# Re-cutting where the tail of the first expert's first-layer weights is staged before the MoE sweep, with the loads, waits and matmul operands that go with it

A Trainium2 kernel in raw Bass, reviewed for correctness before it was run.

## The reference

~~~python
import math
import jax
import jax.numpy as jnp
from jax import lax
import numpy as np
D_MODEL = 1024
BATCH = 1
SEQ = 256
DEPTH = 1
CHUNK = 64
Q_BLOCK = 128
A_HEADS = 8
A_HEAD_DIM = 64
A_WIDTH = A_HEADS * A_HEAD_DIM
IDX_HEADS = 8
IDX_DIM = 64
IDX_TOPK_MAX = 256
B_HEADS = 4
B_QK_DIM = 64
B_V_DIM = 128
B_QK_WIDTH = B_HEADS * B_QK_DIM
B_WIDTH = B_HEADS * B_V_DIM
MIX_WIDTH = A_WIDTH + B_WIDTH
IN_WIDTH = 3 * A_WIDTH + IDX_HEADS * IDX_DIM + IDX_DIM + IDX_HEADS + 2 * B_QK_WIDTH + 2 * B_WIDTH
REL_BUCKETS = 32
REL_MAX_DIST = 128
N_EXPERTS = 32
TOP_K = 4
D_FF = 1024
SWIGLU_LIMIT = 7.0
SWIGLU_ALPHA = 1.702
ROPE_BASE = 10000.0
RMS_EPS = 1e-5
LN_EPS = 1e-6
kernel_name = "hybrid_dsa_retention_moe_block"
def rms_norm(x, gain):
    xf = x.astype(jnp.float32)
    y = xf * lax.rsqrt(jnp.mean(xf * xf, axis=-1, keepdims=True) + RMS_EPS)
    return (y * gain.astype(jnp.float32)).astype(x.dtype)
def layer_norm(x, gain, bias):
    xf = x.astype(jnp.float32)
    mu = jnp.mean(xf, axis=-1, keepdims=True)
    var = jnp.mean(jnp.square(xf - mu), axis=-1, keepdims=True)
    y = (xf - mu) * lax.rsqrt(var + LN_EPS)
    return (y * gain.astype(jnp.float32) + bias.astype(jnp.float32)).astype(x.dtype)
def t5_bucket(rel):
    nb = REL_BUCKETS // 2
    max_exact = nb // 2
    ret = jnp.where(rel > 0, nb, 0)
    n = jnp.abs(rel)
    nf = jnp.maximum(n, 1).astype(jnp.float32)
    large = max_exact + (jnp.log(nf / max_exact) / math.log(REL_MAX_DIST / max_exact)
                         * (nb - max_exact)).astype(jnp.int32)
    large = jnp.minimum(large, nb - 1)
    return ret + jnp.where(n < max_exact, n, large)
def rotary(x, pos):
    half = x.shape[-1] // 2
    inv = 1.0 / (ROPE_BASE ** jnp.linspace(0.0, 1.0, half, dtype=jnp.float32))
    ang = pos.astype(jnp.float32)[:, None] * inv[None, :]
    cos = jnp.cos(ang)[None, :, None, :]
    sin = jnp.sin(ang)[None, :, None, :]
    xf = x.astype(jnp.float32)
    x1, x2 = xf[..., :half], xf[..., half:]
    return jnp.concatenate([x1 * cos - x2 * sin, x2 * cos + x1 * sin], axis=-1).astype(x.dtype)
def dsa_attention(q, k, v, q_idx, k_idx, w_idx, rel_bias, topk):
    bsz, s, h, dh = q.shape
    nb = s // Q_BLOCK
    key_pos = jnp.arange(s, dtype=jnp.int32)
    scale = dh ** -0.5
    def blockify(a):
        return a.reshape(bsz, nb, Q_BLOCK, *a.shape[2:]).swapaxes(0, 1)
    def one_block(args):
        blk, qb, qib, wb = args
        q_pos = blk * Q_BLOCK + jnp.arange(Q_BLOCK, dtype=jnp.int32)
        limit = (q_pos // CHUNK + 1) * CHUNK
        admissible = key_pos[None, :] < limit[:, None]
        dots = jnp.einsum('bqhd,bsd->bqhs', qib, k_idx, preferred_element_type=jnp.float32)
        score = jnp.einsum('bqhs,bqh->bqs', jax.nn.relu(dots), wb.astype(jnp.float32))
        score = jnp.where(admissible[None], score, -jnp.inf)
        _, idx = lax.top_k(score, topk)
        valid = idx < limit[None, :, None]
        k_sel = jax.vmap(lambda kb, ib: kb[ib])(k, idx)
        v_sel = jax.vmap(lambda vb, ib: vb[ib])(v, idx)
        logits = jnp.einsum('bqhd,bqkhd->bhqk', qb, k_sel,
                            preferred_element_type=jnp.float32) * scale
        bias = rel_bias.astype(jnp.float32)[t5_bucket(idx - q_pos[None, :, None])]
        logits = logits + jnp.transpose(bias, (0, 3, 1, 2))
        logits = jnp.where(valid[:, None], logits, -jnp.inf)
        p = jax.nn.softmax(logits, axis=-1).astype(v.dtype)
        return jnp.einsum('bhqk,bqkhd->bqhd', p, v_sel)
    out = lax.map(one_block, (jnp.arange(nb, dtype=jnp.int32), blockify(q),
                              blockify(q_idx), blockify(w_idx)))
    return out.swapaxes(0, 1).reshape(bsz, s, h, dh)
def retention(q, k, v):
    bsz, s, h, dk = q.shape
    dv = v.shape[-1]
    nc = s // CHUNK
    f32 = jnp.float32
    log_g = jnp.log(1.0 - 2.0 ** (-5.0 - jnp.arange(h, dtype=f32)))
    n = jnp.arange(CHUNK, dtype=f32)
    diff = n[:, None] - n[None, :]
    decay = jnp.where(diff >= 0, jnp.exp(log_g[:, None, None] * jnp.maximum(diff, 0.0)), 0.0)
    zeta = jnp.exp(log_g[:, None] * (CHUNK - 1.0 - n)[None, :])
    xi = jnp.exp(log_g[:, None] * (n + 1.0)[None, :])
    chunk_decay = jnp.exp(log_g * CHUNK)
    qc = q.reshape(bsz, nc, CHUNK, h, dk).astype(f32)
    kc = k.reshape(bsz, nc, CHUNK, h, dk).astype(f32) * (dk ** -0.5)
    vc = v.reshape(bsz, nc, CHUNK, h, dv).astype(f32)
    scores = jnp.einsum('bcnhd,bcmhd->bchnm', qc, kc) * decay[None, None]
    intra = jnp.einsum('bchnm,bcmhe->bcnhe', scores, vc)
    kv = jnp.einsum('bcmhd,hm,bcmhe->cbhde', kc, zeta, vc)
    def step(state, kv_c):
        return chunk_decay[None, :, None, None] * state + kv_c, state
    _, prev = lax.scan(step, jnp.zeros((bsz, h, dk, dv), f32), kv)
    cross = jnp.einsum('bcnhd,cbhde,hn->bcnhe', qc, prev, xi)
    return (intra + cross).reshape(bsz, s, h, dv)
def moe_ffn(h, w_router, b_router, w1, b1, w2, b2):
    logits = (jnp.einsum('bsd,de->bse', h, w_router) + b_router).astype(jnp.float32)
    top_val, top_idx = lax.top_k(logits, TOP_K)
    gates = jax.nn.softmax(top_val, axis=-1)
    combine = jnp.sum(jax.nn.one_hot(top_idx, N_EXPERTS, dtype=jnp.float32)
                      * gates[..., None], axis=-2).astype(h.dtype)
    out = jnp.zeros(h.shape, h.dtype)
    for e in range(N_EXPERTS):
        z = jnp.einsum('bsd,df->bsf', h, w1[e]) + b1[e]
        glu = jnp.minimum(z[..., 0::2], SWIGLU_LIMIT)
        lin = jnp.clip(z[..., 1::2], -SWIGLU_LIMIT, SWIGLU_LIMIT)
        act = glu * jax.nn.sigmoid(SWIGLU_ALPHA * glu) * (lin + 1.0)
        out = out + combine[..., e:e + 1] * (jnp.einsum('bsf,fd->bsd', act, w2[e]) + b2[e])
    return out
def setup_inputs(seed: int = 0) -> dict:
    key = jax.random.key(seed)
    ks = jax.random.split(key, 16)
    f32 = jnp.float32
    def nrm(k, shape, scale):
        return jax.random.normal(k, shape, f32) * scale
    return {
        "x": nrm(ks[0], (BATCH, SEQ, D_MODEL), 1.0),
        "norm1_gain": 1.0 + nrm(ks[1], (DEPTH, D_MODEL), 0.02),
        "w_in": nrm(ks[2], (DEPTH, D_MODEL, IN_WIDTH), D_MODEL ** -0.5),
        "rel_bias": nrm(ks[3], (REL_BUCKETS, A_HEADS), 0.5),
        "idx_k_ln_gain": 1.0 + nrm(ks[4], (DEPTH, IDX_DIM), 0.02),
        "idx_k_ln_bias": nrm(ks[5], (DEPTH, IDX_DIM), 0.02),
        "ret_gn_gain": 1.0 + nrm(ks[6], (DEPTH, B_WIDTH), 0.02),
        "w_out": nrm(ks[7], (DEPTH, MIX_WIDTH, D_MODEL), MIX_WIDTH ** -0.5),
        "norm2_gain": 1.0 + nrm(ks[8], (DEPTH, D_MODEL), 0.02),
        "w_router": nrm(ks[9], (DEPTH, D_MODEL, N_EXPERTS), D_MODEL ** -0.5),
        "b_router": nrm(ks[10], (DEPTH, N_EXPERTS), 0.01),
        "w_mlp1": nrm(ks[11], (DEPTH, N_EXPERTS, D_MODEL, 2 * D_FF), D_MODEL ** -0.5),
        "b_mlp1": nrm(ks[12], (DEPTH, N_EXPERTS, 2 * D_FF), 0.01),
        "w_mlp2": nrm(ks[13], (DEPTH, N_EXPERTS, D_FF, D_MODEL), D_FF ** -0.5),
        "b_mlp2": nrm(ks[14], (DEPTH, N_EXPERTS, D_MODEL), 0.01),
        "final_gain": 1.0 + nrm(ks[15], (D_MODEL,), 0.02),
    }
def reference(x, norm1_gain, w_in, rel_bias, idx_k_ln_gain, idx_k_ln_bias, ret_gn_gain,
              w_out, norm2_gain, w_router, b_router, w_mlp1, b_mlp1, w_mlp2, b_mlp2,
              final_gain):
    bsz, s, _ = x.shape
    topk = min(IDX_TOPK_MAX, s // 4)
    pos = jnp.arange(s, dtype=jnp.int32)
    sizes = (A_WIDTH, A_WIDTH, A_WIDTH, IDX_HEADS * IDX_DIM, IDX_DIM, IDX_HEADS,
             B_QK_WIDTH, B_QK_WIDTH, B_WIDTH, B_WIDTH)
    cuts = np.cumsum(sizes)[:-1].tolist()
    idx_w_scale = (IDX_HEADS ** -0.5) * (IDX_DIM ** -0.5)
    for layer in range(DEPTH):
        h = rms_norm(x, norm1_gain[layer])
        proj = jnp.einsum('bsd,dn->bsn', h, w_in[layer])
        q_a, k_a, v_a, q_i, k_i, w_i, q_b, k_b, v_b, g_b = jnp.split(proj, cuts, axis=-1)
        q_a = q_a.reshape(bsz, s, A_HEADS, A_HEAD_DIM)
        k_a = k_a.reshape(bsz, s, A_HEADS, A_HEAD_DIM)
        v_a = v_a.reshape(bsz, s, A_HEADS, A_HEAD_DIM)
        q_i = q_i.reshape(bsz, s, IDX_HEADS, IDX_DIM)
        k_i = layer_norm(k_i, idx_k_ln_gain[layer], idx_k_ln_bias[layer])
        w_i = w_i * idx_w_scale
        out_a = dsa_attention(q_a, k_a, v_a, q_i, k_i, w_i, rel_bias, topk)
        out_a = out_a.reshape(bsz, s, A_WIDTH)
        q_b = rotary(q_b.reshape(bsz, s, B_HEADS, B_QK_DIM), pos)
        k_b = rotary(k_b.reshape(bsz, s, B_HEADS, B_QK_DIM), pos)
        v_b = v_b.reshape(bsz, s, B_HEADS, B_V_DIM)
        y_b = retention(q_b, k_b, v_b)
        mu = jnp.mean(y_b, axis=-1, keepdims=True)
        var = jnp.mean(jnp.square(y_b - mu), axis=-1, keepdims=True)
        y_b = ((y_b - mu) * lax.rsqrt(var + LN_EPS)).reshape(bsz, s, B_WIDTH)
        y_b = (y_b * ret_gn_gain[layer].astype(jnp.float32)).astype(x.dtype)
        out_b = jax.nn.silu(g_b) * y_b
        mixed = jnp.concatenate([out_a, out_b], axis=-1)
        x = x + jnp.einsum('bsm,md->bsd', mixed, w_out[layer])
        h2 = rms_norm(x, norm2_gain[layer])
        x = x + moe_ffn(h2, w_router[layer], b_router[layer], w_mlp1[layer],
                        b_mlp1[layer], w_mlp2[layer], b_mlp2[layer])
    return rms_norm(x, final_gain)
_drawn_inputs = setup_inputs
def setup_inputs(seed=0):
    import zlib
    import numpy as np
    out = dict(_drawn_inputs(seed))
    spreads = {}
    factors = {'b_mlp1': 8.0, 'b_mlp2': 8.0, 'final_gain': 2.863}
    for name, (base, spread) in spreads.items():
        noise = np.random.default_rng([zlib.crc32(name.encode()), seed]).standard_normal(out[name].shape)
        drawn = base * np.exp(spread * noise) if base else spread * noise
        out[name] = jnp.asarray(drawn.astype(out[name].dtype))
    for name, factor in factors.items():
        out[name] = (out[name] * factor).astype(out[name].dtype)
    return out
~~~

## The kernel before

This version passed the check below.

Parts that the change does not touch are left out, as marked.

~~~python
import numpy as np
import concourse.bass as bass
from concourse import mybir
from contextlib import ExitStack
F32 = mybir.dt.float32
BF16 = mybir.dt.bfloat16
I32 = mybir.dt.int32
ALU = mybir.AluOpType
ACT = mybir.ActivationFunctionType
AX = mybir.AxisListType
P = 128
D = 1024
S = 256
TT = S // P
KD = D // P
CH = 64
AH, DH = 8, 64
BH, BV = 4, 128
TOPK_KEYS = 64
NE, TOPK, FF = 32, 4, 1024
SLOTS = 64
HALVES = 14
WHOLE = (15, 29)
SWEEPS = S // SLOTS
KW = P + S
RMS_EPS, LN_EPS = 1e-5, 1e-6
IDX_SCALE = (8 ** -0.5) * (64 ** -0.5)
NEG = -3.0e38
TAKEN = -3.3e38
MASKED = -1.0e30
FAR = 1024.0
REL = 384
# ... lines 33 to 36 left out
def constants():
# ... lines 38 to 50 left out
    slot = np.tile(np.arange(SLOTS, dtype=np.float32) + FAR, (P, 1))
# ... lines 52 to 56 left out
def hybrid_block(nc, x, norm1_gain, w_in, rel_bias, idx_k_ln_gain, idx_k_ln_bias, ret_gn_gain, w_out,
# ... lines 58 to 60 left out
    with ctx:
        def sb(name, shape, dt=F32):
            return ctx.enter_context(nc.sbuf_tensor(name, shape, dt))
        def sem(name):
            return ctx.enter_context(nc.semaphore(name))
        w1r = sb("w1r", [P, 16, 2048])
        w2r = sb("w2r", [P, 4, 2048])
        acc = sb("acc", [P, TT, D])
        hx = sb("hx", [P, 2048])
        arena = sb("arena", [P, 5888])
        bias3 = sb("bias3", [96, 2048], BF16)
# ... lines 72 to 84 left out
        def carve(region, at, shape):
            n = int(np.prod(shape))
            v = region[:, at:at + n]
            if len(shape) == 2:
# ... lines 89 to 92 left out
        w2flat = w2r[:, :, :].rearrange("p a b -> p (a b)")
        low = w1r[:, 8:12, :].rearrange("p a b -> p (a b)")
        high = w1r[:, 12:16, :].rearrange("p a b -> p (a b)")
        win = [w1r[:, 2 * i:2 * i + 2, :].rearrange("p a (k n) -> p (a k) n", k=4) for i in range(4)]
        hT = carve(hx, 0, [KD, S])
        xcos, xsin = carve(w2flat, 0, [TT, 512]), carve(w2flat, 1024, [TT, 512])
        qiT = carve(w2flat, 2048, [4, S])
# ... lines 100 to 124 left out
        L = carve(arena, 2048, [AH, KW])
# ... lines 126 to 131 left out
        x2T = carve(arena, 3840, [KD, S])
        w1_extra = carve(arena, 3840, [2048])
        x2n = carve(arena, 2304, [512])
        wr = carve(arena, 2816, [KD, NE])
        behind, ones = carve(arena, 3072, [P]), carve(arena, 3200, [P])
        half_extra = carve(arena, 2304, [1024])
        lg, lw = carve(arena, 3328, [TT, 40]), carve(arena, 3408, [TT, 40])
        chosen, ex = carve(arena, 3488, [TT, NE]), carve(arena, 3552, [TT, NE])
# ... lines 140 to 154 left out
        actT_last = carve(arena, 1792, [4, P])
        fgb = w1r[:, 8, 0:1024]
        res = w1r[:, 9:10, :].rearrange("p a (t d) -> p (a t) d", t=TT)
        ps = ctx.enter_context(nc.psum_tensor("ps", [P, 8, 512], F32))
        x_in = [sem(f"x_in{t}") for t in range(TT)]; cols_sb = sem("cols_sb"); small_in = sem("small_in"); tables_in = sem("tables_in"); gain_in = sem("gain_in"); rot_in = sem("rot_in")
        wki_in = sem("wki_in"); dec_in = sem("dec_in"); late_in = sem("late_in"); sums_scaled = sem("sums_scaled"); rank_in = sem("rank_in"); wr_in = sem("wr_in"); late_consts = sem("late_consts")
        win_in = [sem(f"win_in{i}") for i in range(4)]
        wout_in = sem("wout_in"); w2_whole = sem("w2_whole")
        relT_out = sem("relT_out"); relb_in = sem("relb_in")
        bias_in = sem("bias_in"); b2_in = sem("b2_in"); gates_ready = sem("gates_ready"); bias_part = sem("bias_part"); bias_left = sem("bias_left"); pool_chain = sem("pool_chain")
# ... lines 165 to 189 left out
        dve_chain = sem("dve_chain")
        w1_in = [sem(f"w1_in{i}") for i in range(8)]
        w2_in = [sem(f"w2_in{i}") for i in range(2)]
        w1_half = [sem(f"w1_half{i}") for i in range(4)]
# ... lines 194 to 205 left out
        def z_bank(base, e):
            return 2 if isinstance(base, int) and isinstance(e, int) and e == 1 else 4
        block = ctx.enter_context(nc.Block())
        x_v = x[0].rearrange("(t p) d -> p t d", p=P)
        win_v = w_in[0].rearrange("(k p) n -> p k n", p=P)
        w1_v = w_mlp1[0].rearrange("e (c p i a) f -> e c i p (a f)", c=2, p=P, i=2)
        w1_c = w_mlp1[0].rearrange("e (c p j) f -> e c p (j f)", c=2, p=P)
        w2_v = w_mlp2[0].rearrange("e (p c j) d -> e c p (j d)", c=2, p=P)
        w2_p = w_mlp2[0].rearrange("e (p j) d -> e p (j d)", p=P)
        C_QI, C_QKB, C_VB, C_GB, C_QA, C_KA, C_VA = range(7)
        QKB_BANKS, VB_BANKS, GB_BANKS = (0, 1, 2, 3), (4, 5, 6, 7), (3, 2, 0, 1)
        SUMS = {C_QKB: 3, C_VB: 7, C_GB: 11}
        CHUNK_COL = (1536, 2120, 2632, 3144, 0, 512, 1024)
        @block.sync
        def _(sp):
            def load_win(c):
                if c >= 4:
                    sp.wait_ge(proj_done, c - 2)
                sp.dma_start(win[c % 4], win_v[:, :, CHUNK_COL[c]:CHUNK_COL[c] + 512]).then_inc(win_in[c % 4], 16)
            def load_w1(e, i, pair):
                sp.dma_start(w1r[:, 2 * pair:2 * pair + 2, :].rearrange("p a f -> p (a f)"), w1_v[e, i // 2, i % 2]).then_inc(w1_in[pair], 16)
            def load_w2(e, c):
                sp.dma_start(w2r[:, 2 * c:2 * c + 2, :].rearrange("p a f -> p (a f)"), w2_v[e, c]).then_inc(w2_in[c], 16)
            sp.dma_start(acc[:, 0, :], x_v[:, 0]).then_inc(x_in[0], 16)
            sp.dma_start(acc[:, 1, :], x_v[:, 1]).then_inc(x_in[1], 16)
            sp.dma_start(wki, win_v[:, :, 2048:2120]).then_inc(wki_in, 16)
            for k, landed in ((0, win_in[C_QI]), (4, win_rest)):
                sp.dma_start(win[C_QI][:, k:k + 4, :], win_v[:, k:k + 4, CHUNK_COL[C_QI]:CHUNK_COL[C_QI] + 512]).then_inc(landed, 16)
            sp.dma_start(bsrc[0:32, :], b_mlp1[0]).then_inc(bias_in, 16)
            load_win(1)
            load_win(2)
            sp.dma_start(dec, c_dec.rearrange("p (h n) -> p h n", h=BH)).then_inc(dec_in, 16)
            load_win(3)
            for c in range(4, 7):
                load_win(c)
            for i in range(4):
                sp.dma_start(b2f[32 * i:32 * i + 32, :], b_mlp2[0][:, 512 * (i % 2):512 * (i % 2) + 512]).then_inc(b2_in, 16)
            sp.wait_ge(proj_done, 5)
            load_w1(2, 3, 3)
            sp.wait_ge(proj_done, 6)
            load_w1(0, 0, 0)
            sp.wait_ge(L_ready, 4)
            sp.wait_ge(qkbT_tr, 2)
            sp.wait_ge(row_mm, 1)
            for c in range(2):
                load_w2(0, c)
            sp.wait_ge(proj_done, 7)
            load_w1(0, 1, 1)
            sp.wait_ge(mixB_sb, 2)
            sp.dma_start(wout[:, 4:8], w_out[0].rearrange("(k p) n -> p k n", p=P)[:, 4:8]).then_inc(wout_in, 16)
            sp.dma_start(wout[:, 0:4], w_out[0].rearrange("(k p) n -> p k n", p=P)[:, 0:4]).then_inc(wout_in, 16)
            sp.wait_ge(log_mm, 4)
            load_w1(1, 2, 6)
            sp.wait_ge(proj_done, 8)
            sp.dma_start(w1r[:, 4:6, :].rearrange("p a f -> p (a f)")[:, 0:3072], w1_v[0, 1, 0, :, 0:3072]).then_inc(w1_in[2], 16)
            sp.dma_start(hx[:, :], w1_v[0, 1, 1, :, 0:2048]).then_inc(w1_in[3], 16)
            sp.wait_ge(half_mm, 1)
            load_w1(1, 1, 5)
            sp.wait_ge(p_tr, AH)
            sp.dma_start(behind, c_rank[:, 0:P]).then_inc(rank_in, 16)
            sp.dma_start(ones, c_rank[:, P:2 * P]).then_inc(rank_in, 16)
            sp.dma_start(wr, w_router[0].rearrange("(k p) e -> p k e", p=P)).then_inc(wr_in, 16)
            sp.wait_ge(pv_done, 4)
            load_w1(1, 3, 7)
            sp.dma_start(w1r[:, 5, 1024:2048], w1_v[2, 1, 0, :, 3072:4096]).then_inc(dec_in, 16)
            sp.wait_ge(out_mm, 4)
            load_w1(1, 0, 4)
            sp.wait_ge(route_mm, 2)
            sp.dma_start(w1_extra, w1_v[0, 1, 1, :, 2048:4096]).then_inc(w1_in[3], 16)
            sp.wait_ge(rank_mm, 2)
            sp.dma_start(half_extra, w1_v[0, 1, 0, :, 3072:4096]).then_inc(rank_in, 16)
            def next_half(base, e, par, h):
                sp.wait_ge(w1_used, 8 * base + (8 * (e - 2) + 4 * h + 4))
                at = 8 * par + 4 * h
                sp.dma_start(w1r[:, at:at + 4, :].rearrange("p a f -> p (a f)"), w1_c[e, h]).then_inc(w1_half[2 * par + h], 16)
            def next_two(base, e, par, h, second):
                for i, landed in enumerate((w1_half[2 * par + h], second)):
                    sp.wait_ge(w1_used, 8 * base + (8 * (e - 2) + 4 * h + 2 * i + 2))
                    at = 8 * par + 4 * h + 2 * i
                    sp.dma_start(w1r[:, at:at + 2, :].rearrange("p a f -> p (a f)"), w1_v[e, h, i]).then_inc(landed, 16)
            def next_w1(base, e, par, pairs=range(4)):
                for i in pairs:
                    sp.wait_ge(w1_used, 8 * base + (8 * (e - 2) + 2 * i + 2))
                    load_w1(e, i, 4 * par + i)
            def next_pairs(base, e, par):
                for i in range(4):
                    sp.wait_ge(w1_used, 8 * base + (8 * (e - 2) + 2 * i + 2))
                    at = 8 * par + 2 * i
                    sp.dma_start(w1r[:, at:at + 2, :].rearrange("p a f -> p (a f)"), w1_v[e, i // 2, i % 2]).then_inc(w1_half[2 * par + i // 2], 16)
            def next_w2_rows(base, e):
                for k in range(4):
                    sp.wait_ge(w2_used, 4 * base + (4 * (e - 1) + k + 1))
                    sp.dma_start(w2r[:, k, :], w2_v[e, k // 2, :, 2048 * (k % 2):2048 * (k % 2) + 2048]).then_inc(w2_in[k // 2], 16)
            def next_w2(base, e):
                for c in range(2):
                    sp.wait_ge(w2_used, 4 * base + (4 * (e - 1) + 2 * c + 2))
                    load_w2(e, c)
            def next_w2_whole(base, e):
                sp.wait_ge(w2_used, 4 * base + (4 * (e - 1) + 4))
                sp.dma_start(w2r[:, :, :].rearrange("p a f -> p (a f)"), w2_p[e]).then_inc(w2_whole, 16)
            def last_w2(base):
                for e, at in ((NE - 2, 0), (NE - 1, 4)):
                    for k in range(4):
                        sp.wait_ge(w1_used, 8 * base + 8 * (NE - 2) + at + k + 1)
                        if at + k < 7:
                            sp.dma_start(w1r[:, at + k, :], w2_v[e, k // 2, :, 2048 * (k % 2):2048 * (k % 2) + 2048]).then_inc(w2_last[at + k], 16)
                        else:
                            sp.dma_start(w1r[:, 7, 0:1024], w2_v[e, 1, :, 2048:3072]).then_inc(w2_last[7], 16)
                            sp.dma_start(w1r[:, 7, 1024:2048], w2_v[e, 1, :, 3072:4096]).then_inc(w2_last[8], 16)
            def rest_of_sweep(base):
                def ahead(e, x, par, load=next_w2):
# ... lines 317 to 323 left out
                def by_row(e, par, rows):
                    for k in rows:
                        pair = 4 * par + k // 2
                        sp.wait_ge(w1_used, 8 * base + 8 * (e - 2) + k + 1)
                        sp.dma_start(w1r[:, 8 * par + k, :], w1_v[e, k // 4, k // 2 % 2, :, 2048 * (k % 2):2048 * (k % 2) + 2048]).then_inc((w1_early, w1_in[pair])[k % 2], 16)
                by_row(2, 0, range(5 if isinstance(base, int) else 6))
                if isinstance(base, int):
                    sp.wait_ge(w1_used, 6)
                    sp.dma_start(w1r[:, 5, 0:1024], w1_v[2, 1, 0, :, 2048:3072]).then_inc(w1_in[2], 16)
                    sp.wait_ge(w1_used, 7)
                    sp.dma_start(hx[:, :], w1_v[3, 1, 1, :, 2048:4096]).then_inc(w1_early, 16)
                    by_row(3, 1, range(6))
                    sp.wait_ge(w1_used, 15)
                    sp.dma_start(w1r[:, 14, :], w1_v[3, 1, 1, :, 0:2048]).then_inc(w1_in[7], 16)
                else:
                    next_w1(base, 2, 0, range(3, 4))
                    by_row(3, 1, range(6))
# ... lines 341 to 359 left out
                next_w2_whole(base, NE - 5)
                next_two(base, NE - 3, 1, 0, w1_in[0])
                next_half(base, NE - 3, 1, 1)
                next_w2_whole(base, NE - 4)
                next_half(base, NE - 2, 0, 0)
                next_two(base, NE - 2, 0, 1, w1_in[1])
                next_w1(base, NE - 1, 1)
                for c, at, rows, landed in ((0, 0, 2, w2_in[0]), (1, 2, 1, w2_in[1]), (1, 3, 1, w2_whole)):
# ... lines 368 to 428 left out
        def _(act):
# ... lines 430 to 544 left out
            def sigmoid(base, e):
                act.wait_ge(glu_ready, base + e + 1)
                if not (isinstance(e, int) and e == 0 and isinstance(base, int)):
                    act.wait_ge(act_ready, base + e)
                nc.scalar.activation(sig, glu, ACT.Sigmoid, scale=1.702).then_inc(sig_ready, 1)
# ... lines 550 to 568 left out
            def step(base, hb, m, par, first=False, last=False):
                e = 2 * m + par
                if not (first and par == 0):
                    sigmoid(base, e - 1)
                take_hg(base, e + 1)
                if not (first and par == 0):
                    take_act(base, e - 1)
                if par == 1 and first and isinstance(base, int):
                    take_gateT()
                if par == 1:
                    take_gT(hb, m)
                if not (first and par == 0) and not last:
                    take_y(base, e - 1, 1 - par)
            def final(base, hb):
# ... lines 583 to 593 left out
            def sweep(base, hb, start=False):
                if not start:
                    take_hg(base, 0)
                step(base, hb, 0, 0, first=True)
# ... lines 598 to 624 left out
        def _(dve):
# ... lines 626 to 678 left out
            for t in range(TT):
                for which in range(2):
                    ins = v.tensor_scalar(rot[:, which, t, :], rot[:, which, t, :], st[:, 6 + t:7 + t], None, ALU.mult)
                ins.then_inc(sums_scaled, 1)
            def weight_sums(c, parts=range(4)):
                w, (t2, t3, t4) = win[c], wsum[c - C_QKB]
                b11, b12, b21, b22 = (w[:, k:k + 4, n:n + 256] for k in (0, 4) for n in (0, 256))
                dve.wait_ge(win_in[c], 16)
                for j in parts:
                    to, a, b = ((t3, b22, b12), (b12, b12, b11), (t2, b22, b12), (t4, t2, b21))[j]
                    v.tensor_tensor(to, a, b, ALU.subtract).then_inc(sums_scaled, 1)
# ... lines 690 to 712 left out
            for h in range(AH):
                dve.wait_ge(idx_relu, h // 2 + 1)
                hot = relu[:, (h // 2) % 2, h % 2, :]
                for t, (a, b) in enumerate(((0, P), (P, KW))):
                    w = kiw[:, t, 64 + h:65 + h]
                    if h == 0:
                        ins = v.tensor_scalar(score[:, a:b], hot[:, a:b], w, None, ALU.mult)
                    else:
                        ins = v.scalar_tensor_tensor(score[:, a:b], hot[:, a:b], w, score[:, a:b], ALU.mult, ALU.add)
                ins.then_inc(idx_added, 1)
# ... lines 723 to 728 left out
            for r in range(TOPK_KEYS // 8):
                src = score if r == 0 else left
                v.max(st[:, 36:44], src[:, 0:P]).then_inc(dve_chain, 1)
                v.max(st[:, 44:52], src[:, P:KW]).then_inc(dve_chain, 1)
# ... lines 733 to 887 left out
            def one_hot(base, e, par, free=True):
                if free:
                    dve.wait_ge(hg_tr, base + e - 1)
                    dve.wait_ge(w1_used, 8 * base + 8 * (e - 1))
                if not (isinstance(e, int) and e == 1 and isinstance(base, int)):
                    v.tensor_scalar(sel_z[:, par, :], pick[0:96, bass.ds(e, 1)].to_broadcast((96, SLOTS)), 1.0, None, ALU.mult)
                for t in range(TT):
# ... lines 895 to 935 left out
            def step(base, hb, m, par, first=False, residual=False):
                e = 2 * m + par
                one_hot(base, e + 1, 1 - par, free=not (first and par == 0))
                if not (first and par == 0):
                    swiglu(base, e - 1, z_bank(base, e - 1), free=not (first and par == 1))
                if residual:
                    base_sum(0)
# ... lines 943 to 945 left out
                if par == 1:
                    gated_one_hot(base, hb, e + 1, m + 1, 0)
                else:
                    gated_one_hot(base, hb, e + 1, m, 1)
            def take_y_half(base, e, par, bank):
# ... lines 951 to 961 left out
            def sweep(base, hb, start=False):
                if start:
                    gates()
                    dve.wait_ge(late_consts, 1)
                else:
                    one_hot(base, 0, 0, free=False)
                if start:
                    take_first_hgT()
                else:
                    take_hgT(base, 0, 0)
                step(base, hb, 0, 0, first=True)
# ... lines 973 to 1010 left out
        def _(pe):
# ... lines 1012 to 1064 left out
            ins.then_inc(kiT_tr, 1)
            halves = (slice(0, 64), slice(64, 128))
            def index_scores(j):
                b = 4 + 2 * (j % 2)
# ... lines 1069 to 1073 left out
                if j >= 2:
                    pe.wait_ge(idx_relu, j - 1)
                for i, rows in enumerate(halves):
                    mm(ps[:, b + i, 0:P], qiT[rows, j, 0:P], kiT[rows, 0:P], start=True, stop=True)
                for i, rows in enumerate(halves):
                    ins = mm(ps[:, b + i, P:KW], qiT[rows, j, P:S], kiT[rows, :], start=True, stop=True)
                ins.then_inc(idx_mm, 1)
            def seven(c, banks, between=None, ready=None):
# ... lines 1082 to 1085 left out
                for i, (a, b, made) in enumerate(((a11, b11, 0), (a12, b21, 0), (s3, t3, 1), (s1, b12, 2), (s2, t2, 3), (a22, t4, 4), (s4, b22, 4))):
                    if made:
                        pe.wait_ge(sums_scaled, SUMS[c] + made)
                    if ready is not None and i % 2 == 0 and ready[i // 2] is not None:
                        pe.wait_ge(*ready[i // 2])
                    for k in range(4):
                        ins = mm(ps[:, banks[i // 2], 256 * (i % 2):256 * (i % 2) + 256], a[:, k, :], b[:, k, :], start=(k == 0), stop=(k == 3))
                    ins.then_inc(products if i < 6 else proj_done, 1)
                    if between is not None and i in between:
                        index_scores(between.index(i))
            pe.wait_ge(kiw_sb, 2)
# ... lines 1097 to 1113 left out
            for g in range(2):
                for i, rows in enumerate(halves):
                    mm(ps[:, 4 + 2 * g + i, 0:S], kbT[rows, g, 0:P], qbT[rows, g, :], start=True, stop=True)
                for i, rows in enumerate(halves):
                    ins = mm(ps[:, 4 + 2 * g + i, S:KW], kbT[rows, g, P:S], qbT[rows, g, P:S], start=True, stop=True)
                ins.then_inc(ret_s, 1)
# ... lines 1120 to 1136 left out
            def logits(j):
# ... lines 1138 to 1142 left out
                if j >= 2:
                    pe.wait_ge(log_sb, 2 * j - 2)
                for i, rows in enumerate(halves):
                    mm(ps[:, b + i, 0:P], qaT[rows, j, 0:P], kaT[rows, j, 0:P], start=True, stop=True)
                for i, rows in enumerate(halves):
                    ins = mm(ps[:, b + i, P:KW], qaT[rows, j, P:S], kaT[rows, j, :], start=True, stop=True)
                ins.then_inc(log_mm, 1)
# ... lines 1150 to 1157 left out
            ins.then_inc(proj_done, 1)
            pe.wait_ge(wout_in, 32)
            for t in range(TT):
                if t == 1:
# ... lines 1162 to 1166 left out
            def values(g):
                pe.wait_ge(pT_act, g + 1)
                pe.wait_ge(pT_dve, g + 1)
                if g >= 2:
                    pe.wait_ge(mixA_sb, g - 1)
                for i, rows in enumerate(halves):
                    h = 2 * g + i
                    mm(ps[rows, 6 + g % 2, 0:S], va[:, 0, DH * h:DH * h + DH], pT[:, h % 4, 0:S], start=True, stop=False)
                for i, rows in enumerate(halves):
                    h = 2 * g + i
                    ins = mm(ps[rows, 6 + g % 2, P:S], va[:, 1, DH * h:DH * h + DH], pT[:, h % 4, S:KW], start=False, stop=True)
# ... lines 1178 to 1231 left out
            def z_bias(base, e, par, free=True):
                if free:
                    pe.wait_ge(z_read, base + e)
                for n in range(2):
                    for c in range(2):
                        cols_z = bias3[:, 1024 * n:1024 * n + 1024].rearrange("p (q s) -> p q s", s=16)[:, :, 8 * c:8 * c + 8]
                        mm(ps[64 * c:64 * c + 64, z_bank(base, e) + n, :], sel_z[:, par, :], cols_z, start=True, stop=False)
            project(0, 0)
            project(0, 1)
# ... lines 1241 to 1247 left out
            x2_T(1, 0)
            project(1, 1, range(3, 4))
            route(1, range(0, 4))
            last_x2_T(0)
            pe.wait_ge(rank_in, 32)
            pe.wait_ge(chosen_ready, 1)
            mm(ps[:, 6, 64:64 + NE], behind, chosen[:, 0, :], start=True, stop=True).then_inc(rank_mm, 1)
            last_x2_T(1)
            route(1, range(4, 8))
            gather_first(0)
            mm(ps[:, 6, 64 + NE:64 + 2 * NE], ones, chosen[:, 0, :], start=True, stop=False)
            pe.wait_ge(chosen_ready, 2)
            mm(ps[:, 6, 64 + NE:64 + 2 * NE], behind, chosen[:, 1, :], start=False, stop=True).then_inc(rank_mm, 1)
            pe.wait_ge(bias_part, 3)
            pe.wait_ge(late_consts, 2)
            z_bias(0, 0, 0, free=False)
            gather_first(1).then_inc(first_made, 1)
            z_bias(0, 1, 1, free=False)
            for i in range(2):
                pe.wait_ge(first_copied, i + 1)
                if i == 1:
                    pe.wait_ge(late_consts, 3)
                for j in (2 * i, 2 * i + 1):
                    ins = nc.tensor.transpose(ps[:, 7 - i, P * j:P * j + P], hg[:, P * j:P * j + P], ident)
                ins.then_inc((first_made, hg_tr)[i], 1)
            keep_busy(1, 0)
            def gather(base, e, par):
                pe.wait_ge(p_ready, base + e)
                for t in range(TT):
                    for c in range(2):
                        ins = mm(ps[64 * c:64 * c + 64, 7, :], onehotP[:, par, t, :], acc[:, t, 512 * c:512 * c + 512],
                                 start=(t == 0), stop=(t == TT - 1))
                ins.then_inc(gathered, 1)
            def gather_T(base, e):
                pe.wait_ge(hg_sb, base + e)
                for j in range(4):
                    ins = nc.tensor.transpose(ps[:, 7, P * j:P * j + P], hg[:, P * j:P * j + P], ident)
                ins.then_inc(hg_tr, 1)
            def z_rows(base, e, lap, k, par, halves, early=None, row=None, second=None, right=None):
                if second is not None and k == second[0]:
                    pe.wait_ge(w1_in[second[1]], 16 * second[2])
                if halves and k % 4 == 0:
                    pe.wait_ge(w1_half[2 * par + k // 4], 16 * lap)
                if not halves and k % 2 == 0:
                    pe.wait_ge(w1_in[4 * par + k // 2], 16 * lap + ((32 if row is not None else 16) if par == 0 and k == 6 else 0) + (second[3] if second is not None and k < 4 else 0))
                if early is not None:
                    pe.wait_ge(w1_early, 16 * early)
                for n in range(2):
                    for c in range(2):
                        cols_z = (right if n == 1 and right is not None else (w1r[:, 8 * par + k, :] if row is None else row)[:, 1024 * n:1024 * n + 1024]).rearrange("p (q s) -> p q s", s=16)[:, :, 8 * c:8 * c + 8]
                        ins = mm(ps[64 * c:64 * c + 64, z_bank(base, e) + n, :], hgT[:, par, k % 4, 64 * (k // 4):64 * (k // 4) + 64],
                                 cols_z, start=False, stop=(k == 7))
                ins.then_inc(w1_used, 1)
            def act_T(base, e, lin=lin):
                pe.wait_ge(act_ready, base + e + 1)
                pe.wait_ge(hgT_sb, base + hgT_until(e))
                for j in range(4):
                    ins = nc.tensor.transpose(ps[:, 7, P * j:P * j + P], lin[:, P * j:P * j + P], ident)
                ins.then_inc(act_tr, 1)
            def hgT_until(e):
                return min(e + 3, NE) if isinstance(e, int) else e + 3
            def down(base, wb, e, par, free=True, ks=range(8), whole=None, odd=None):
                pe.wait_ge(actT_sb, base + e + 1)
                if free:
                    pe.wait_ge(y_sb, base + e)
                for k in ks:
                    if whole is None and k % 4 == 0:
                        pe.wait_ge(w2_in[k // 4], 16 * wb + 16 * (e + 1) + (0 if isinstance(e, int) and e == 0 else 16))
                    if whole is not None and k == 0:
                        pe.wait_ge(w2_whole, 16 * whole)
                    if odd is not None and k == 6:
                        pe.wait_ge(w2_whole, 16 * odd)
                    for c in range(2):
                        at = 64 * (par ^ c)
                        col = 1024 * (k % 2) + 512 * c
                        ins = mm(ps[at:at + 64, 6, :], actT[:, k % 4, 64 * (k // 4):64 * (k // 4) + 64],
                                 w2r[:, k // 2, col:col + 512], start=(k == 0), stop=(k == 7))
                    if k % 2 == 1:
                        ins.then_inc(w2_used, 1)
            def down_late(par, row, act, ks, landed, hb, bank):
                for k in ks:
                    if k in landed:
                        pe.wait_ge(w2_last[landed[k]], hb + 16)
                    for c in range(2):
                        at = 64 * (par ^ c)
                        col = 1024 * (k % 2) + 512 * c
                        ins = mm(ps[at:at + 64, bank, :], act[:, k % 4, 64 * (k // 4):64 * (k // 4) + 64],
                                 w1r[:, row + k // 2, col:col + 512], start=(k == 0), stop=(k == 7))
                    if k % 2 == 1:
                        ins.then_inc(w2_used, 1)
# ... lines 1338 to 1342 left out
            def scatter(base, hb, j, t):
                if t == 0:
                    pe.wait_ge(y_sb, base + 2 * j + 2)
                    pe.wait_ge(gT_sb, hb + j + 1)
                if isinstance(base, int) and isinstance(j, int) and j == 0:
                    pe.wait_ge(based, t + 1)
                    pe.wait_ge(b2_in, 64)
# ... lines 1350 to 1368 left out
                        ins = nc.tensor.transpose(ps[:, 7, S * which + P * t:S * which + P * t + P], gated[:, t, which, :], ident)
                ins.then_inc(gT_tr, 1)
            def step(base, hb, wb, rb, m, par, first=False, last=False, whole=False):
                e = 2 * m + par
                halves = not (isinstance(m, int) and m < 2)
                if halves:
                    lap = rb * (HALVES - par + 2 - par) + m + (0 if par == 1 or (isinstance(m, int) and m == 2) else 1)
                else:
                    lap = rb * (2 + par) + m + 1
                head = first and par == 0
                second = {(14, 1): (2, 0, rb * 3 + 3, 0), (15, 0): (6, 1, rb * 3 + 3, 0), (0, 0): (8, 0, 0, 16 * rb), (1, 0): (8, 0, 0, 16 * rb)}.get((m, par)) if isinstance(m, int) else None
                if head and isinstance(base, int):
                    pe.wait_ge(hgT_part, 1)
                else:
                    if not (first and isinstance(base, int)):
                        z_bias(base, e, par, free=not first or par == 1)
                    pe.wait_ge(hgT_sb, base + e + 1)
                z_rows(base, e, lap, 0, par, halves, second=second, early=6 * rb + 7 if isinstance(m, int) and (m, par) == (1, 0) else None)
                z_rows(base, e, lap, 1, par, halves, second=second)
                if par == 0 and not first:
                    pe.wait_ge(gT_sb, hb + m)
                if not head:
                    gather(base, e + 1, 1 - par)
                if head and isinstance(base, int):
                    pe.wait_ge(hgT_sb, base + e + 1)
                z_rows(base, e, lap, 2, par, halves, second=second)
                if isinstance(base, int) and isinstance(m, int) and (m, par) == (1, 0):
                    pe.wait_ge(first_copied, 3)
                    for t in range(TT):
                        open_sum(t)
                if par == 1 and not first:
                    scatter(base, hb, m - 1, 0)
                z_rows(base, e, lap, 3, par, halves, second=second)
                if not head:
                    gather_T(base, e + 1)
                z_rows(base, e, lap, 4, par, halves, second=second)
                if par == 1 and not first:
                    scatter(base, hb, m - 1, 1)
                if isinstance(base, int) and isinstance(m, int) and (m, par) == (0, 0):
                    pe.wait_ge(rank_in, 48)
                if isinstance(base, int) and isinstance(m, int) and (m, par) == (1, 0):
                    pe.wait_ge(dec_in, 32)
                z_rows(base, e, lap, 5, par, halves, second=second, right=half_extra if head and isinstance(base, int) else None)
                if not head:
                    act_T(base, e - 1)
                if head:
                    gather(base, e + 1, 1 - par)
                z_rows(base, e, lap, 6, par, halves, second=second, row=hx if head and isinstance(base, int) else None)
                if par == 1 and first and isinstance(base, int):
                    gate_T()
                if par == 1:
                    gates_T(base, hb, m)
                if head:
                    gather_T(base, e + 1)
                z_rows(base, e, lap, 7, par, halves, second=second, row=w1_extra if head and isinstance(base, int) else hx if isinstance(base, int) and isinstance(m, int) and (m, par) == (1, 1) else None)
                if last:
                    pe.wait_ge(y_sb, base + e - 1)
                    pe.wait_ge(gT_sb, hb + m)
                    for t in range(TT):
                        add_expert(t, 0, gT)
                if not head and not last:
                    down(base, wb, e - 1, 1 - par, free=not (first and par == 1), whole=rb * 15 + (e - WHOLE[0]) if whole else None)
            def final(base, hb, wb, rb):
                e, lap = NE - 1, rb * 3 + 3
                z_bias(base, e, 1)
                pe.wait_ge(hgT_sb, base + e + 1)
                for k in range(5):
                    z_rows(base, e, lap, k, 1, False)
                act_T(base, e - 1)
                for k in range(5, 7):
                    z_rows(base, e, lap, k, 1, False)
                gates_T(base, hb, NE // 2 - 1)
                z_rows(base, e, lap, 7, 1, False)
                down(base, wb, e - 2, 1, odd=rb * 15 + 15)
                pe.wait_ge(gT_sb, hb + NE // 2)
                act_T(base, e, lin_last)
                pe.wait_ge(z_read, base + e + 1)
                down_late(0, 0, actT_30, range(4), {0: 0, 2: 1}, hb, 4)
                pe.wait_ge(y_sb, base + e - 1)
                pe.wait_ge(y_dve, 3 * rb + 1)
                add_expert(0, 1, gT)
                down_late(0, 0, actT_30, range(4, 6), {4: 2}, hb, 4)
                add_expert(1, 1, gT)
                down_late(0, 0, actT_30, range(6, 8), {6: 3}, hb, 4)
                pe.wait_ge(actT_sb, base + e + 1)
                down_late(1, 4, actT_last, range(2), {0: 4}, hb, 5)
                pe.wait_ge(y_sb, base + e)
                pe.wait_ge(y_dve, 3 * rb + 2)
                add_expert(0, 0, gT_last)
                down_late(1, 4, actT_last, range(2, 8), {2: 5, 4: 6, 6: 7, 7: 8}, hb, 5)
                add_expert(1, 0, gT_last).then_inc(part_sum, 1)
                pe.wait_ge(y_sb, base + e + 1)
                pe.wait_ge(y_dve, 3 * rb + 3)
# ... lines 1462 to 1464 left out
            def sweep(base, hb, wb, rb, start=False):
                if not start:
                    gather(base, 0, 0)
                    gather_T(base, 0)
# ... lines 1469 to 1491 left out
_INS = ["x", "norm1_gain", "w_in", "rel_bias", "idx_k_ln_gain", "idx_k_ln_bias", "ret_gn_gain", "w_out",
        "norm2_gain", "w_router", "b_router", "w_mlp1", "b_mlp1", "w_mlp2", "b_mlp2", "final_gain"]
def kernel(**inputs):
# ... lines 1495 to 1499 left out
    for name, a in named:
        arrays[name] = a
        args.append(nc.dram_tensor(name, a.shape, mybir.dt.from_np(a.dtype), kind="ExternalInput").ap())
    args.append(nc.dram_tensor("out", (1, S, D), F32, kind="ExternalOutput").ap())
    args.append(nc.dram_tensor("rel_table", (AH, P, REL), F32, kind="Internal").ap())
# ... lines 1505 to 1508 left out
~~~

## The change

The right half of k=5 and the row blocks k=6 and k=7 of expert 0's first weight matrix are staged in the spare regions `hx`, `w1_extra` and `half_extra`. The change re-cuts those pieces so that the space which frees earliest holds the columns used earliest, and the space which frees last, `half_extra`, holds the last half block. The tensor engine then waits for the latest transfer only at k=7 rather than at k=5. `z_rows` takes a pair of half-row operands, `parts`, in place of the single `right` override.

~~~diff
--- before.py
+++ after.py
@@ -257,9 +257,10 @@
             sp.wait_ge(log_mm, 4)
             load_w1(1, 2, 6)
             sp.wait_ge(proj_done, 8)
             sp.dma_start(w1r[:, 4:6, :].rearrange("p a f -> p (a f)")[:, 0:3072], w1_v[0, 1, 0, :, 0:3072]).then_inc(w1_in[2], 16)
-            sp.dma_start(hx[:, :], w1_v[0, 1, 1, :, 0:2048]).then_inc(w1_in[3], 16)
+            sp.dma_start(hx[:, 0:1024], w1_v[0, 1, 0, :, 3072:4096]).then_inc(wout_in, 16)
+            sp.dma_start(hx[:, 1024:2048], w1_v[0, 1, 1, :, 0:1024]).then_inc(w1_in[3], 16)
             sp.wait_ge(half_mm, 1)
             load_w1(1, 1, 5)
             sp.wait_ge(p_tr, AH)
             sp.dma_start(behind, c_rank[:, 0:P]).then_inc(rank_in, 16)
@@ -270,11 +271,11 @@
             sp.dma_start(w1r[:, 5, 1024:2048], w1_v[2, 1, 0, :, 3072:4096]).then_inc(dec_in, 16)
             sp.wait_ge(out_mm, 4)
             load_w1(1, 0, 4)
             sp.wait_ge(route_mm, 2)
-            sp.dma_start(w1_extra, w1_v[0, 1, 1, :, 2048:4096]).then_inc(w1_in[3], 16)
+            sp.dma_start(w1_extra, w1_v[0, 1, 1, :, 1024:3072]).then_inc(w1_in[3], 16)
             sp.wait_ge(rank_mm, 2)
-            sp.dma_start(half_extra, w1_v[0, 1, 0, :, 3072:4096]).then_inc(rank_in, 16)
+            sp.dma_start(half_extra, w1_v[0, 1, 1, :, 3072:4096]).then_inc(rank_in, 16)
             def next_half(base, e, par, h):
                 sp.wait_ge(w1_used, 8 * base + (8 * (e - 2) + 4 * h + 4))
                 at = 8 * par + 4 * h
                 sp.dma_start(w1r[:, at:at + 4, :].rearrange("p a f -> p (a f)"), w1_c[e, h]).then_inc(w1_half[2 * par + h], 16)
@@ -1282,20 +1283,20 @@
                 pe.wait_ge(hg_sb, base + e)
                 for j in range(4):
                     ins = nc.tensor.transpose(ps[:, 7, P * j:P * j + P], hg[:, P * j:P * j + P], ident)
                 ins.then_inc(hg_tr, 1)
-            def z_rows(base, e, lap, k, par, halves, early=None, row=None, second=None, right=None):
+            def z_rows(base, e, lap, k, par, halves, early=None, row=None, second=None, parts=None):
                 if second is not None and k == second[0]:
                     pe.wait_ge(w1_in[second[1]], 16 * second[2])
                 if halves and k % 4 == 0:
                     pe.wait_ge(w1_half[2 * par + k // 4], 16 * lap)
                 if not halves and k % 2 == 0:
-                    pe.wait_ge(w1_in[4 * par + k // 2], 16 * lap + ((32 if row is not None else 16) if par == 0 and k == 6 else 0) + (second[3] if second is not None and k < 4 else 0))
+                    pe.wait_ge(w1_in[4 * par + k // 2], 16 * lap + ((32 if parts is not None else 16) if par == 0 and k == 6 else 0) + (second[3] if second is not None and k < 4 else 0))
                 if early is not None:
                     pe.wait_ge(w1_early, 16 * early)
                 for n in range(2):
                     for c in range(2):
-                        cols_z = (right if n == 1 and right is not None else (w1r[:, 8 * par + k, :] if row is None else row)[:, 1024 * n:1024 * n + 1024]).rearrange("p (q s) -> p q s", s=16)[:, :, 8 * c:8 * c + 8]
+                        cols_z = (parts[n] if parts is not None else (w1r[:, 8 * par + k, :] if row is None else row)[:, 1024 * n:1024 * n + 1024]).rearrange("p (q s) -> p q s", s=16)[:, :, 8 * c:8 * c + 8]
                         ins = mm(ps[64 * c:64 * c + 64, z_bank(base, e) + n, :], hgT[:, par, k % 4, 64 * (k // 4):64 * (k // 4) + 64],
                                  cols_z, start=False, stop=(k == 7))
                 ins.then_inc(w1_used, 1)
             def act_T(base, e, lin=lin):
@@ -1403,25 +1404,28 @@
                     gather_T(base, e + 1)
                 z_rows(base, e, lap, 4, par, halves, second=second)
                 if par == 1 and not first:
                     scatter(base, hb, m - 1, 1)
-                if isinstance(base, int) and isinstance(m, int) and (m, par) == (0, 0):
-                    pe.wait_ge(rank_in, 48)
+                split = head and isinstance(base, int)
+                if split:
+                    pe.wait_ge(wout_in, 48)
                 if isinstance(base, int) and isinstance(m, int) and (m, par) == (1, 0):
                     pe.wait_ge(dec_in, 32)
-                z_rows(base, e, lap, 5, par, halves, second=second, right=half_extra if head and isinstance(base, int) else None)
+                z_rows(base, e, lap, 5, par, halves, second=second, parts=(w1r[:, 5, 0:1024], hx[:, 0:1024]) if split else None)
                 if not head:
                     act_T(base, e - 1)
                 if head:
                     gather(base, e + 1, 1 - par)
-                z_rows(base, e, lap, 6, par, halves, second=second, row=hx if head and isinstance(base, int) else None)
+                z_rows(base, e, lap, 6, par, halves, second=second, parts=(hx[:, 1024:2048], w1_extra[:, 0:1024]) if split else None)
                 if par == 1 and first and isinstance(base, int):
                     gate_T()
                 if par == 1:
                     gates_T(base, hb, m)
                 if head:
                     gather_T(base, e + 1)
-                z_rows(base, e, lap, 7, par, halves, second=second, row=w1_extra if head and isinstance(base, int) else hx if isinstance(base, int) and isinstance(m, int) and (m, par) == (1, 1) else None)
+                if split:
+                    pe.wait_ge(rank_in, 48)
+                z_rows(base, e, lap, 7, par, halves, second=second, parts=(w1_extra[:, 1024:2048], half_extra) if split else None, row=hx if isinstance(base, int) and isinstance(m, int) and (m, par) == (1, 1) else None)
                 if last:
                     pe.wait_ge(y_sb, base + e - 1)
                     pe.wait_ge(gT_sb, hb + m)
                     for t in range(TT):
~~~

## The check

The check is the build for the chip, then a run in the instruction-level simulator with its race detector on. The run must end, and the outputs must be finite and agree with the reference within bounds. The ways it can end:

A. it passes
B. a data race: two accesses to the same memory (SBUF, PSUM or DRAM) that nothing orders, a PSUM bank conflict among them
C. a semaphore race: a wait that different increments can meet, or an increment or clear that is not ordered with a wait and can change what the wait sees
D. deadlock or hang: instructions wait on each other for ever, whether the build finds the cycle, the simulator stops, or the run times out
E. NaN or inf turns up in an output or on the way
F. wrong values: finite, but they differ from the reference by more than the check allows
G. a read of memory that was never written or still holds another tile's data, or an access out of bounds
H. the build refuses the kernel: no space, an operand or instruction that the hardware rules do not allow, or a check of the builder such as low-precision accumulation
I. the chip stops the program with an error

## The review, before the run

**Layout.** `w1_v[0, 1, 0]` holds k=4 and k=5 and `w1_v[0, 1, 1]` holds k=6 and k=7, with 2048 columns each.
- `hx[:, 0:1024]` gets columns 3072:4096 of the first, which is the right half of k=5.
- `hx[:, 1024:2048]` gets the left half of k=6.
- `w1_extra` gets columns 1024:3072, the right half of k=6 and the left half of k=7.
- `half_extra` gets the right half of k=7.

The three `parts` tuples name these pieces in the right order. All are `[P, 1024]`, so the `(q s)` rearrange holds. The values are right once the data has landed.

**`w1_in[3]`.** It receives `load_w1(2, 3, 3)`, the `hx` piece and `w1_extra`, 48 in all. At k=6 the wait is 16·1 + 32 = 48, because `parts` is set. Every piece is needed, so no subset can meet the wait. Safe.

**`rank_in`.** Two table loads make 32. The third is issued after `sp.wait_ge(rank_mm, 2)`, and the tensor engine reaches `rank_mm` only past `pe.wait_ge(rank_in, 32)`. The wait for 48 moves to k=7, where `half_extra` is now read. Safe.

**Reuse of `hx` and row 5.** The first write to `hx` still follows `proj_done` 8, which frees `hT`. The refill for expert 3 waits for `w1_used` 7, after the reads at k=5 and k=6. The refill of `w1r[:, 5, 0:1024]` waits for `w1_used` 6. Safe.

**Reuse of `half_extra`.** Its last read moves from k=5 to k=7. Anything in arena 2304:3328 rewritten between those rows would now race. Later owners of that range are in omitted lines. The swiglu results come only after all eight rows, and `hg` is already live at this point, so a clash looks unlikely but is not excluded.

**`wout_in`.** This place deserves the least trust. Before the change it had two increments, from the two halves of `wout`, and one visible wait, `pe.wait_ge(wout_in, 32)`. The change adds a third: `sp.dma_start(hx[:, 0:1024], ...).then_inc(wout_in, 16)`, with a wait for 48 at k=5.

The third load must therefore start only after the tensor engine has passed the wait for 32, or after the sync engine has itself waited for both `wout` transfers. The sync engine issues it after `sp.wait_ge(log_mm, 4)` and `sp.wait_ge(proj_done, 8)`.

`proj_done` counts the small key projection as 1, then chunks 0 to 6 as 2 to 8. This agrees with `load_win(c)` waiting for `c - 2`, and with the reuse of `win[0]`, `win[1]` and `win[2]` at 6, 7 and 8. The eighth increment is the C_VA projection. It is the `ins.then_inc(proj_done, 1)` that stands immediately before `pe.wait_ge(wout_in, 32)`.

So `proj_done` 8 says nothing about that wait having passed. Neither does `log_mm` 4. The sync engine has no wait on the `wout` transfers either. The first sync wait that follows the out-projection is `half_mm`, and it comes after the new load.

All three transfers can be in flight while the tensor engine waits for 32. The value 32 can then come from one `wout` half plus the `hx` piece, or from partial engine counts of all three. The Trainium skill's DMA page says completion is not FIFO per issuing engine, and that two transfers in flight on one semaphore can let a wait pass early. Sharing a queue closes nothing.

The older code respects this: `win_in[C_QI]` and `win_rest` are separate, each `x_in[t]` is separate, and `last_w2` uses nine `w2_last` semaphores on one queue. In a timed run `wout` would probably land first, so the numbers could come out right. The missing order is still there for the race detector. Unprotected reads of `wout` would be the consequence, but the root is the ambiguous count.

**Deadlock.** The totals of 48 on `wout_in`, `w1_in[3]` and `rank_in` are all reached, and no new sync wait is added. No cycle appears.

**Numerics and build.** The contraction order is unchanged, and operand forms match ones already used.

Chances: A 8%, B 5%, C 82%, D 1%, E 0.5%, F 1.5%, G 1%, H 0.5%, I 0.5%.

Forecast: C

## The result

The version failed with a semaphore race.

~~~text
SemaphoreRace: PE (I-3027) waits for semaphore $120 wout_in >= 32, which can be met by SP (I-84) (incremented it to 16), SP (I-85) (incremented it to 32) and also by SP (I-85) (incremented it to 32), SP (I-90) (incremented it to 48): on hardware the wait may pass after either.
~~~

## The repair

A later version passed the same check. Against the failing version:

~~~diff
--- before.py
+++ after.py
@@ -252,19 +252,19 @@
             sp.wait_ge(proj_done, 7)
             load_w1(0, 1, 1)
             sp.wait_ge(mixB_sb, 2)
             sp.dma_start(wout[:, 4:8], w_out[0].rearrange("(k p) n -> p k n", p=P)[:, 4:8]).then_inc(wout_in, 16)
             sp.dma_start(wout[:, 0:4], w_out[0].rearrange("(k p) n -> p k n", p=P)[:, 0:4]).then_inc(wout_in, 16)
             sp.wait_ge(log_mm, 4)
             load_w1(1, 2, 6)
             sp.wait_ge(proj_done, 8)
             sp.dma_start(w1r[:, 4:6, :].rearrange("p a f -> p (a f)")[:, 0:3072], w1_v[0, 1, 0, :, 0:3072]).then_inc(w1_in[2], 16)
-            sp.dma_start(hx[:, 0:1024], w1_v[0, 1, 0, :, 3072:4096]).then_inc(wout_in, 16)
+            sp.dma_start(hx[:, 0:1024], w1_v[0, 1, 0, :, 3072:4096]).then_inc(win_in[1], 16)
             sp.dma_start(hx[:, 1024:2048], w1_v[0, 1, 1, :, 0:1024]).then_inc(w1_in[3], 16)
             sp.wait_ge(half_mm, 1)
             load_w1(1, 1, 5)
             sp.wait_ge(p_tr, AH)
             sp.dma_start(behind, c_rank[:, 0:P]).then_inc(rank_in, 16)
             sp.dma_start(ones, c_rank[:, P:2 * P]).then_inc(rank_in, 16)
             sp.dma_start(wr, w_router[0].rearrange("(k p) e -> p k e", p=P)).then_inc(wr_in, 16)
             sp.wait_ge(pv_done, 4)
             load_w1(1, 3, 7)
@@ -1401,19 +1401,19 @@
                     scatter(base, hb, m - 1, 0)
                 z_rows(base, e, lap, 3, par, halves, second=second)
                 if not head:
                     gather_T(base, e + 1)
                 z_rows(base, e, lap, 4, par, halves, second=second)
                 if par == 1 and not first:
                     scatter(base, hb, m - 1, 1)
                 split = head and isinstance(base, int)
                 if split:
-                    pe.wait_ge(wout_in, 48)
+                    pe.wait_ge(win_in[1], 48)
                 if isinstance(base, int) and isinstance(m, int) and (m, par) == (1, 0):
                     pe.wait_ge(dec_in, 32)
                 z_rows(base, e, lap, 5, par, halves, second=second, parts=(w1r[:, 5, 0:1024], hx[:, 0:1024]) if split else None)
                 if not head:
                     act_T(base, e - 1)
                 if head:
                     gather(base, e + 1, 1 - par)
                 z_rows(base, e, lap, 6, par, halves, second=second, parts=(hx[:, 1024:2048], w1_extra[:, 0:1024]) if split else None)
                 if par == 1 and first and isinstance(base, int):
~~~

## Which parts matter

Each of these was run through the same check:

- only the part of the repair at lines 261 to 261 (from `sp.dma_start(hx[:, 0:1024], w1_v[0, 1, 0, :, 3072:4096]).then_inc(wout`) of the failing version: deadlocked ("DeadlockException: Deadlock detected! / simulate(): machine quiescent with 60 timeline(s) still parked — deadlock: /   core 0 I-118: parked on SemWait { wait: SyncWait { sync_type: semaphore, id: 225, ant_name: Some("w1_used"), wait_mode: sem_ge_imm, wait_value: Some(6), wait_reg: None }, receive_overhead_ns: 0 }")
- only the part of the repair at lines 1410 to 1410 (from `pe.wait_ge(wout_in, 48)`) of the failing version: failed with a semaphore race, as before

## Why

**The fault.** One line causes it: `sp.dma_start(hx[:, 0:1024], w1_v[0, 1, 0, :, 3072:4096]).then_inc(wout_in, 16)`. Before the change `wout_in` had two increments, one for each half of `wout`. `pe.wait_ge(wout_in, 32)` could only be met when both halves had landed. The change adds a third increment of 16, so two of three now make 32.

That would be harmless if the third load could start only after the tensor engine had passed the wait for 32. In the sync engine's code the order is:

1. the two `wout` loads;
2. `sp.wait_ge(log_mm, 4)` and `load_w1(1, 2, 6)`;
3. `sp.wait_ge(proj_done, 8)` and the load into `w1r[:, 4:6, :]`;
4. the new load on `wout_in`.

The count of `proj_done` is 1 for the small key projection and 2 to 8 for chunks 0 to 6. This agrees with `load_win(c)` waiting for `c - 2`. On the tensor engine `ins.then_inc(proj_done, 1)` stands directly before `pe.wait_ge(wout_in, 32)`. So `proj_done` at 8 shows that the engine has come up to the wait, not that it has passed it. The sync engine does not wait for the `wout` loads either, so all three transfers may be in flight at that wait.

The tool's message says this. I-84 and I-85 are the `wout` halves and I-90 is the new load. The wait for 32 can be met by I-84 with I-85, or by I-85 with I-90. In the second case `wout[:, 4:8]` need not have landed.

**The repair.** Two lines change, and both are needed.

- The load now increments `win_in[1]`. With this line alone the race is no longer reported. The run instead goes on into the expert sweep and deadlocks.
- The wait before k=5 becomes `pe.wait_ge(win_in[1], 48)`. With this line alone the semaphore race stays, because the load still counts on `wout_in`.

The deadlock of the first partial run follows from the counts. `wout_in` then stops at 32, while the tensor engine still has `pe.wait_ge(wout_in, 48)` before expert 0's k=5. Rows k=0 to 4 have raised `w1_used` to 5. The increment to 6 comes from k=5, later in the tensor engine's code than the unmet wait. The sync engine's `sp.wait_ge(w1_used, 6)` stands after the `by_row` waits for 1 to 5, and it is parked there. It waits on the tensor engine, which waits for an increment that no longer exists. Only the sync engine's park is printed; the tensor engine's is worked out from the code.

**Cure or silence.** It is a cure. `win_in[1]` is raised to 16 by `load_win(1)` and to 32 by `load_win(5)`. Chunk 5's projection is `proj_done` 7, so the uses of those two loads are over before the sync engine passes `proj_done` 8. The third increment cannot stand in for an earlier one, and 48 needs all three. Chunk 5's own wait is in omitted lines; the passing run supports this reading.

**No part in the fault.** The re-cut columns, the `parts` argument, and the `rank_in` and `w1_in[3]` waits are unchanged by the repair.

**Not settled.** The evidence does not show why the tool lists I-85 with I-90 rather than another pair, or whether the numbers of the failing version would have been right.

## On a chip

Yes, it could do harm: the tensor engine could start the output projection while part of `wout` has not landed and use stale bytes. The Trainium skill's DMA page says that completion is not FIFO per issuing engine, and reports stale reads on trn2 when two transfers in flight shared one semaphore. How often the timing of this kernel would allow it is not shown.

## The review in hindsight

The review forecast C, and the result is C. The step that decided it was to ask what the sync engine knows when it issues the third load: "So `proj_done` 8 says nothing about that wait having passed." It then did the arithmetic that 32 can come "from one `wout` half plus the `hx` piece", which is the alternative the tool printed. It also kept the unprotected `wout` reads as the consequence and the count as the root, which separated C from B.

There is one small flaw. "The first sync wait that follows the out-projection is `half_mm`" says what `half_mm` counts, and no printed line shows its increment. The conclusion does not need it, because `sp.wait_ge(half_mm, 1)` stands after the new load in any case.

Its closed suspicions, `w1_in[3]`, `rank_in` and the column layout, agree with the repaired version, which keeps all of them and passes. The reuse of `half_extra`, which the review left open as unlikely to clash, is also kept there and passes.

## What to carry to other kernels

When a load borrows a semaphore that already has a wait on it, check that the load's issue is ordered after every earlier wait on that semaphore has passed, or after all the increments that such a wait counts have landed. A producer count raised just before the wait does not show that; look for a count raised by work that the waiting engine issues after the wait. Use a semaphore whose earlier increments and waits are provably over, and move the increment and its wait together: here one without the other gave a deadlock or left the race. Issue order on one queue is no substitute, since DMA completion is not FIFO.
